# A change to a kernel

A Trainium2 kernel in raw Bass. Each change is traced through the code before it is run; then its result is given, and at the end why.

## The inputs

From the reference program:

~~~python
D_MODEL = 1024
BATCH = 1
SEQ = 2048
DEPTH = 1
DEC_BATCH = 8
DEC_SEQ = 8
PAST_LEN = 2048
PAGE_SIZE = 128
CONV_DIM = 1024
CONV_WIDTH = 3
N_HEADS = 8
N_KV_HEADS = 2
HEAD_DIM = 128
ATT_DIM = N_HEADS * HEAD_DIM
N_IDX_HEADS = 8
IDX_DIM = 64
TOPK_MAX = 256
Q_BLOCK = 128
EPS = 1e-6
NEG_INF = -1e30
kernel_name = "gated_conv_dsa_parallel_hybrid_step"
_drawn_inputs = setup_inputs
def setup_inputs(seed: int = 0) -> dict:
    key = jax.random.key(seed)
    ks = jax.random.split(key, 24)
    f32 = jnp.float32
    n_pages = PAST_LEN // PAGE_SIZE
    n_used = DEC_BATCH * n_pages
    n_phys = n_used + max(1, n_used // 4)
    p_cols = int(sum(_proj_sizes()))
    page_table = jax.random.permutation(ks[0], n_phys)[:n_used].reshape(DEC_BATCH, n_pages).astype(jnp.int32)
    nrm = lambda k, shape, s: jax.random.normal(k, shape, f32) * s
    return {
        "x_prompt": nrm(ks[1], (BATCH, SEQ, D_MODEL), 1.0),
        "x_sample": nrm(ks[2], (DEC_BATCH, DEC_SEQ, D_MODEL), 1.0),
        "c_prompt": nrm(ks[3], (BATCH, D_MODEL), 1.0),
        "c_sample": nrm(ks[4], (DEC_BATCH, D_MODEL), 1.0),
        "cache_k": nrm(ks[5], (DEPTH, n_phys, PAGE_SIZE, N_KV_HEADS, HEAD_DIM), 1.0),
        "cache_v": nrm(ks[6], (DEPTH, n_phys, PAGE_SIZE, N_KV_HEADS, HEAD_DIM), 1.0),
        "cache_kidx": nrm(ks[7], (DEPTH, n_phys, PAGE_SIZE, IDX_DIM), 1.0),
        "state_conv": nrm(ks[8], (DEPTH, DEC_BATCH, CONV_WIDTH - 1, CONV_DIM), 1.0),
        "page_table": page_table,
        "norm_g": 1.0 + nrm(ks[9], (DEPTH, D_MODEL), 0.05),
        "w_mod": nrm(ks[10], (DEPTH, D_MODEL, 3 * D_MODEL), 0.5 * D_MODEL ** -0.5),
        "b_mod": nrm(ks[11], (DEPTH, 3 * D_MODEL), 0.02),
        "w_in": nrm(ks[12], (DEPTH, D_MODEL, p_cols), D_MODEL ** -0.5),
        "conv_w": nrm(ks[13], (DEPTH, CONV_WIDTH, CONV_DIM), CONV_WIDTH ** -0.5),
        "q_norm": 1.0 + nrm(ks[14], (DEPTH, HEAD_DIM), 0.05),
        "k_norm": 1.0 + nrm(ks[15], (DEPTH, HEAD_DIM), 0.05),
        "w_proj_a": nrm(ks[16], (DEPTH, CONV_DIM, D_MODEL), CONV_DIM ** -0.5),
        "w_proj_b": nrm(ks[17], (DEPTH, ATT_DIM, D_MODEL), ATT_DIM ** -0.5),
        "w_out": nrm(ks[18], (DEPTH, D_MODEL, D_MODEL), D_MODEL ** -0.5),
    }
def setup_inputs(seed=0):
    import zlib
    import numpy as np
    out = dict(_drawn_inputs(seed))
    spreads = {}
    factors = {'cache_k': 6.474, 'cache_v': 5.188, 'cache_kidx': 5.534, 'q_norm': 8.0}
    for name, (base, spread) in spreads.items():
        noise = np.random.default_rng([zlib.crc32(name.encode()), seed]).standard_normal(out[name].shape)
        drawn = base * np.exp(spread * noise) if base else spread * noise
        out[name] = __import__('jax').numpy.asarray(drawn.astype(out[name].dtype))
    for name, factor in factors.items():
        out[name] = (out[name] * factor).astype(out[name].dtype)
    return out
~~~

## The kernel

This version passes the check below. Parts that the changes do not touch are left out, as marked.

~~~python
from contextlib import ExitStack
import numpy as np
import concourse.bass as bass
from concourse import mybir
F32, F32R = mybir.dt.float32, mybir.dt.float32r
BF16, F16 = mybir.dt.bfloat16, mybir.dt.float16
U32, I32 = mybir.dt.uint32, mybir.dt.int32
ALU = mybir.AluOpType
ACT = mybir.ActivationFunctionType
AX_X = mybir.AxisListType.X
P = 128
D = 1024
SEQ = 2048
NSEQ, NNEW = 8, 8
PAGE = 128
NPAGES = 16
PAST = NPAGES * PAGE
RUN = PAST // P
PER_PAGE = PAGE // RUN
HEADS, KV, HD = 8, 2, 128
IH, ID = 8, 64
# ... lines 22 to 24 left out
TILE = 512
TILES = SEQ // TILE
BLOCKS = TILE // P
KC = D // P
NS = NSEQ * NNEW
# ... lines 30 to 39 left out
WIDTH = _at
PROJ_A = [("ki", 0)] + [("k", h) for h in range(KV)] + [("v", h) for h in range(KV)] \
# ... lines 42 to 48 stand in the diff
NUMBER = {g: j for j, g in enumerate(GEMMS)}
def parts(t):
# ... lines 51 to 54 left out
    def __init__(self, sem, values, known, by=1):
        self.sem, self.values, self.known, self.by, self.n = sem, values, known, by, 0
    def mark(self, *event):
        self.n += self.by
        self.values[event] = self.n
        return self.sem, self.by
# ... lines 61 to 63 left out
    def at(self, *event):
        return self.sem, self.values[event] if self.known else 1
    def end(self):
        return self.sem, max(self.values.values(), default=1)
def program(nc, ins, outs, plan):
    known = bool(plan)
    ctx = ExitStack()
    def signal(name, by=1):
        return Signal(ctx.enter_context(nc.semaphore(name)), plan.setdefault(name, {}), known, by)
    banks = plan.setdefault("banks", {})
    def bank(*key):
        return banks[key] if known else 4
# ... lines 76 to 78 left out
        at = cursor[0]
# ... lines 80 to 82 left out
    def at(name, shape, dt, offset):
        return nc.alloc_sbuf_tensor_at(name, shape, dt, offset=offset)
# ... lines 85 to 87 left out
    rKT, rV, rKH, rKL = region(16384), region(16384), region(8192), region(8192)
    rH, rW, rB, rM, rS = region(32768), region(24576), region(32768), region(16384), region(32768)
    KT = at("KT", [P, KV, SEQ], F32, rKT)
# ... lines 91 to 107 left out
    AS = at("AS", [P, 8, TILE], F32, rB + 16384)
    BAH = at("BAH", [P, KC, TILE], F32R, rB)
# ... lines 110 to 115 stand in the diff
    BB = at("BB", [P, HEADS, TILE], F32, rM)
    SC = at("SC", [P, BLOCKS, SEQ], F32, rS)
    MGH = at("MGH", [P, KC, TILE], F32R, rS)
    MGL = at("MGL", [P, KC, TILE], F32R, rS + 16384)
    MW = [at(f"MW{i}", [P, KC, P], F32, rS + 4096 * i) for i in range(8)]
# ... lines 121 to 127 stand in the diff
    DG = [at(f"DG{i}", [P, 256], F32, rJ + 2048 + 1024 * i) for i in range(2)]
    GT = own("GT", [P, TILE], F16)
# ... lines 130 to 134 left out
    AM = own("AM", [P, KC, 9])
    WI = own("WI", [P, BLOCKS, IH])
# ... lines 137 to 142 stand in the diff
    EPSC = small(20, 1)
    LO, HI, MID, CNT, NEED, ABS = (small(24 + 6 * i, 5) for i in range(6))
# ... lines 145 to 160 left out
    sKT, sKIH, sKIL = (at("sKT", [P, KV, NS], F32, free_k[9]),
                       at("sKIH", [P, P], F32R, free_k[9] + 512), at("sKIL", [P, P], F32R, free_k[9] + 1024))
    sQI = at("sQI", [P, IH, NS], F32R, free_k[10])
    sWR = at("sWR", [P, NSEQ, IH, NNEW], F32, free_k[11])
# ... lines 165 to 184 left out
    SC0 = at("SC0", [P, BLOCKS, TILE], F32, rS)
    sST = at("sST", [P, RUN + 1, NS], F32, rS + 8192)
# ... lines 187 to 195 stand in the diff
    sPT = at("sPT", [P, RUN, P], F32, rT)
    sPTN = at("sPTN", [NS, P], F32, rT + 8192)
# ... lines 198 to 201 left out
    SCT = at("SCT", [P, KC, 9], F32, rM + 12288)
# ... lines 203 to 207 left out
    ps = [ctx.enter_context(nc.psum_tensor(f"ps{i}", [P, TILE], F32)) for i in range(8)]
# ... lines 209 to 212 left out
        signal(n) for n in ("biased", "conv_t", "conv_store", "constants_v", "xs_mod"))
    abs_values = plan.setdefault("abs_values", {})
    PAIRS = range(NSEQ // 2)
    PAGE_USES = [(what, 2 * u + e) for u in PAIRS for what in "kv" for e in range(2)]
    page_slot = lambda *use: PAGE_USES.index(use) % 3
# ... lines 218 to 223 stand in the diff
    ma_in = [signal(f"ma_in{i}", 16) for i in range(2)]
    xr_in = [signal(f"xr_in{i}", 16) for i in range(2)]
# ... lines 226 to 228 left out
    q_out = [signal(f"q_out{i}", 16) for i in range(2)]
    ma_out = [signal(f"ma_out{i}", 16) for i in range(2)]
    y_out = [signal(f"y_out{i}", 16) for i in range(2)]
    k_out, ki_out, v_out, s_out = (signal(n, 16) for n in ("k_out", "ki_out", "v_out", "s_out"))
# ... lines 233 to 239 stand in the diff
    product, evac = signal("product"), signal("evac")
    s_parts, s_parts_copy = signal("s_parts"), signal("s_parts_copy")
    aux_done, root, kt_ready, w8_ready, a_done = (
        signal(n) for n in ("aux_done", "root", "kt_ready", "w8_ready", "a_done"))
    idx_done, relu, scored, causal, mask = (signal(n) for n in ("idx_done", "relu", "scored", "causal", "mask"))
    kx_t, kx_high, kx_split, s_idx, s_sum, s_score_t = (
        signal(n) for n in ("kx_t", "kx_high", "kx_split", "s_idx", "s_sum", "s_score_t"))
    u_ready, taps, conv, ba_high, ba_ready, gate_mul = (
        signal(n) for n in ("u_ready", "taps", "conv", "ba_high", "ba_ready", "gate_mul"))
# ... lines 249 to 254 stand in the diff
    s_bx, s_bx_copy, s_kt, s_kt_copy, s_qk, s_logits, s_exp, s_pt, s_pt_copy, s_dg, s_pv, s_rb, s_attn, s_attn_z = (
# ... lines 256 to 261 stand in the diff
    def pieces(w):
        return [(c, min(TILE, w - c)) for c in range(0, w, TILE)]
    def weights(t, n, f):
        if n in ("pa", "pb", "wo"):
            src, col = ins[{"pa": "w_proj_a", "pb": "w_proj_b", "wo": "w_out"}[n]], f * P
# ... lines 267 to 272 stand in the diff
    p_use = lambda *use: PT_NUMBER[use]
# ... lines 274 to 277 left out
        before = p_use(t, u, c) - 3
# ... lines 279 to 287 left out
    def _(sp):
        def load_w(j):
            if j >= len(GEMMS):
                return
            if j >= 3:
                sp.wait_ge(*product.at(j - 3, last_part(GEMMS[j - 3][0])))
            sp.dma_start(WR[j % 3][:, :, :], weights(*GEMMS[j])).then_inc(*w_in_[j % 3].mark(j))
# ... lines 295 to 328 left out
        def store_a(t, i):
# ... lines 330 to 339 left out
            if n == "v":
                sp.wait_ge(*a_done.at(t, i, "P"))
                sp.dma_start(outs["v_prompt"][0, 0, r, f].rearrange("(b p) d -> p b d", p=P),
                             V[:, BLOCKS * t:BLOCKS * (t + 1), f * HD:(f + 1) * HD]).then_inc(*v_out.mark(t, f))
            if n == "q":
                sp.wait_ge(*a_done.at(t, i, "P"))
                sp.dma_start(q_scratch[t, :, f], QO[f % 2][:, :]).then_inc(*q_out[f % 2].mark(t, f))
            if t == 0 and n in ("k", "v") and f == 1:
                sp.wait_ge(*a_done.at(t, i, "S"))
                name, src = ("k_sample", sKO) if n == "k" else ("v_sample", sV)
                sp.dma_start(outs[name][0].rearrange("s t h d -> (s t) (h d)"), src[:, :]).then_inc(*s_out.mark(n))
# ... lines 351 to 356 stand in the diff
                         YO[f % 2][:, :, :]).then_inc(*y_out[f % 2].mark(t, f))
        for t in range(TILES):
# ... lines 359 to 365 left out
            for i in range(len(PROJ_B)):
                j = first + len(PROJ_A) + i
                if j + 3 not in AFTER_PAGES:
                    load_w(j + 3)
                n, f = GEMMS[j - 2][1:]
# ... lines 371 to 380 stand in the diff
                elif u == 0:
                    sp.wait_ge(*gate_mul.at(t, KC - 1, "P"))
                    sp.wait_ge(*ma_out[0].at(t, KC - 2))
                    sp.wait_ge(*q_out[0].at(t, 6))
# ... lines 385 to 392 stand in the diff
            for f in range(KC):
                if f >= 2:
                    sp.wait_ge(*merged.at(t, f - 2, "P"))
                else:
# ... lines 397 to 402 stand in the diff
                    sp.wait_ge(*y_sum.at(t, f - 2, "P"))
# ... lines 404 to 425 left out
    def _(act):
        def link(ins_):
            ins_.then_inc(*act_step.mark(act_step.n))
            act.wait_ge(act_step.sem, act_step.n)
        def split_high(j):
            if j < len(GEMMS):
                act.wait_ge(*w_in_[j % 3].at(j))
                act.activation(WH[j % 3][:, :, :], WR[j % 3][:, :, :], ACT.Copy).then_inc(*w_high.mark(j))
# ... lines 434 to 537 left out
        def evac_b(t, i, j):
            parts_out(t, j)
            n, f = PROJ_B[i]
            for p in parts(t):
# ... lines 542 to 568 left out
                elif n == "zb":
                    dst, func = (SZB if p == "P" else sSZB)[:, f, :], ACT.Silu
                else:
# ... lines 572 to 599 stand in the diff
                src = ps[bank("sst", c)][0:NS, :]
                if c < 4:
                    ins_ = act.activation(by_slot(sSC[:, 0:PAST])[:, 4 * c:4 * c + 4, :], src.rearrange("t (i q) -> t i q", i=4), ACT.Copy)
                else:
                    ins_ = act.activation(sSC[:, PAST:PAST + NS], src[:, 0:NS], ACT.Copy)
                ins_.then_inc(*s_bx_copy.mark("sc", c))
# ... lines 606 to 613 left out
        def sample_attention():
            for u in PAIRS:
# ... lines 616 to 621 left out
                for m, (e, kv, c) in enumerate(KEY_GROUPS):
# ... lines 623 to 627 left out
                    act.activation(sKPT[:, c * TILE:(c + 1) * TILE], ps[5 + m % 2][:, :], ACT.Copy).then_inc(*s_kt_copy.mark(u, m))
                act.wait_ge(*s_logits.at(u))
                act.activation(sL[:, :], sL[:, :], ACT.Exp, bias=NM[:, 0, 0:1], accum_out=SUM[:, 0, 0:1]).then_inc(*s_exp.mark(u))
                for c in range(5):
# ... lines 632 to 634 left out
                    else:
                        ins_ = act.activation(sPTN[:, :], ps[5][0:NS, 0:P], ACT.Copy)
# ... lines 637 to 642 stand in the diff
                    w = width(BLOCKS * t + UNITS[u][0])
                    for hh in range(2):
                        act.wait_ge(*row_max.at(t, u, hh))
# ... lines 646 to 648 left out
                        ins_.then_inc(*expd.mark(t, u, hh))
                if u >= 1:
                    v = u - 1
                    act.wait_ge(*rb.at(t, v))
# ... lines 653 to 658 stand in the diff
                        if on_act(c):
# ... lines 660 to 697 left out
        for t in range(TILES):
# ... lines 699 to 704 left out
                j += 1
# ... lines 706 to 713 stand in the diff
                n, f = PROJ_B[i]
# ... lines 715 to 717 left out
                if n == "uh" and f:
# ... lines 719 to 730 stand in the diff
                split_high(j + 2)
# ... lines 732 to 751 left out
    def _(pe):
        freed = {}
        count = [0]
        def claim(b):
            if b in freed:
                pe.wait_ge(*freed.pop(b))
        def aux(*key):
            b = 4 + count[0] % 4
            count[0] += 1
            banks[key] = b
            claim(b)
            return b
        def mm(out, lhsT, rhs, start=True, stop=True, **more):
            return pe.matmul(out, lhsT, rhs, start=start, stop=stop, **more)
        def turn(out, in_):
            n = in_.shape[0]
            a = in_.base_partition() if callable(in_.base_partition) else in_.base_partition
            return pe.transpose(out, in_, ident[a:a + n, a:a + n])
        pe.wait_ge(*constants.at("all"))
        pe.wait_ge(*rows_in.at("all"))
        turn(ps[4][:, 0:58], ROWS[:, :]).then_inc(*prep_t.mark("rows"))
# ... lines 773 to 776 left out
        for k in range(KC):
# ... lines 778 to 790 stand in the diff
        freed[7] = mod_ready.at("AM")
# ... lines 792 to 888 left out
        def index(t):
            for blk in index_blocks(t):
                for h in range(IH):
                    if h % 2 == 0:
                        pe.wait_ge(*a_done.at(t, PROJ_A.index(("qi", h // 2)), "P"))
                    for c, n in pieces(width(BLOCKS * t + blk)):
# ... lines 895 to 897 left out
                        mm(ps[b][:, 0:n], q, KIL[:, c:c + n], False, True).then_inc(*idx_done.mark(t, blk, h, c))
# ... lines 899 to 930 stand in the diff
            b = aux("sidx", s, c)
            for pg in range(4):
                out = ps[b][:, pg * NS:(pg + 1) * NS]
                q = sQI[:, :, s * NNEW:(s + 1) * NNEW]
                mm(out, sKPH[n % 2][:, pg * P:(pg + 1) * P], q, True, False)
                ins_ = mm(out, sKPL[n % 2][:, pg * P:(pg + 1) * P], q, False, True)
            ins_.then_inc(*s_idx.mark(s, c))
            freed[b] = s_sum.at(s, c)
        def sample_attention():
            for u in PAIRS:
# ... lines 941 to 947 left out
                def turn_page(m):
                    e, kv, c = KEY_GROUPS[m]
# ... lines 950 to 998 left out
                mm(ps[7][:, P:2 * P], ones[:, :], DG[0][:, 0:P], skip_group_check=True).then_inc(*s_rb.mark(u))
                freed[7] = s_attn.at(u)
# ... lines 1001 to 1015 stand in the diff
            blk, pr = UNITS[u]
# ... lines 1017 to 1048 left out
        def turn_y(t, f, j):
            for p in parts(t):
                b = aux("y", t, f, p)
                if p == "P":
                    pe.wait_ge(*evac.at(j, p))
                    for blk in range(BLOCKS):
                        ins_ = turn(ps[b][:, blk * P:(blk + 1) * P], T[1 + f % 2][:, blk * P:(blk + 1) * P])
                else:
                    pe.wait_ge(*gated.at(f))
                    ins_ = turn(ps[b][0:NS, 0:P], sYT[f % 2][:, :])
# ... lines 1059 to 1065 stand in the diff
            for i in range(len(PROJ_A)):
                products(j)
                if i:
                    after_a(t, i - 1, j - 1)
                if i >= 2:
                    turn_keys(t, i - 2)
# ... lines 1072 to 1081 stand in the diff
            head_logits(t, 0)
            for u in range(len(UNITS)):
# ... lines 1084 to 1106 left out
    def _(dve):
        def link(ins_):
            ins_.then_inc(*dve_step.mark(dve_step.n))
            dve.wait_ge(dve_step.sem, dve_step.n)
# ... lines 1111 to 1133 left out
        def norm(t):
            for p in parts(t):
# ... lines 1136 to 1150 left out
                        ins_ = dve.tensor_scalar(XN[:, b, :], XN[:, b, :], r1[:, b:b + 1], None, ALU.mult)
                else:
# ... lines 1153 to 1159 stand in the diff
            dve.tensor_tensor(AM[:, :, :], AM[:, :, :], COL[:, 0:8].unsqueeze(2).to_broadcast([P, 8, 9]), ALU.mult
                              ).then_inc(*mod_ready.mark("AM"))
        def modulate(t):
            for k in range(KC):
                dve.wait_ge(*x_mod.at(t, k))
                if t and k == 0:
                    dve.wait_ge(*product.at(len(GEMMS) // TILES * t - KC - 1, last_part(t - 1)))
                dve.tensor_copy(HTH[:, k, :], T[3 + k % 2][:, :]).then_inc(*h_high.mark(t, k, "P"))
            if t == 0:
                dve.wait_ge(*x_t.at(t, "S"))
                v4 = lambda ap: ap.rearrange("p (k s t) -> p k s t", k=KC, s=NSEQ)
# ... lines 1171 to 1175 left out
                dve.tensor_copy(sHTH[:, :, :], T[0][:, :].rearrange("p (k t) -> p k t", k=KC)).then_inc(*h_high.mark(t, "S"))
        def item_a(t, i, j):
            n, f = PROJ_A[i]
            for p in parts(t):
# ... lines 1180 to 1183 left out
                if n == "ki":
                    dve.wait_ge(*evac.at(j, p))
                    hi, lo = (KIH, KIL) if prompt else (sKIH, sKIL)
                    cols = [slice(t * TILE, (t + 1) * TILE)] if prompt else [slice(0, NS), slice(NS, 2 * NS)]
# ... lines 1188 to 1259 left out
        def weigh(t):
            for blk in index_blocks(t):
                runs = pieces(width(BLOCKS * t + blk))
                for h in range(IH):
                    for c, n in runs:
# ... lines 1265 to 1270 left out
                        if h == 0:
                            dve.tensor_scalar(dst, x, w, None, ALU.mult).then_inc(*scored.mark(r))
                        else:
                            dve.wait_ge(*scored.at(r - len(runs)))
                            dve.scalar_tensor_tensor(dst, x, w, dst, ALU.mult, ALU.add).then_inc(*scored.mark(r))
        def sample_index():
# ... lines 1277 to 1283 stand in the diff
                dve.tensor_reduce(sST[:, 4 * c:4 * c + 4, s * NNEW:(s + 1) * NNEW],
                                  rl.rearrange("p (g h t) -> p g t h", g=4, h=IH), AX_X, ALU.add).then_inc(*s_sum.mark(s, c))
            for s in range(NSEQ):
                for c in range(4):
                    n = 4 * s + c
# ... lines 1289 to 1302 stand in the diff
            if t == 0:
# ... lines 1304 to 1307 left out
            if t == 0:
                link(dve.memset(ABS[:, :], 1.0))
                link(dve.memset(CNT[:, :], 0.0))
                dve.wait_ge(*s_bx_copy.at("sc", 4))
# ... lines 1312 to 1369 left out
        def mask_logits(t, u):
            blk, pr = UNITS[u]
# ... lines 1372 to 1377 left out
                    ins_ = dve.tensor_tensor_reduce(LP[:, u % 2, hh, c:c + n], ps[bank("qk", t, u, hh, c)][:, 0:n],
                                                    scores(t)[:, blk, c:c + n], 1.0, -3e38, ALU.add, ALU.max,
                                                    PM[:, u % 2, hh, x:x + 1])
# ... lines 1381 to 1384 left out
        def finish(t, u):
            blk, pr = UNITS[u]
# ... lines 1387 to 1390 left out
        def attend(t):
# ... lines 1392 to 1395 left out
            for u in range(len(UNITS)):
# ... lines 1397 to 1406 left out
                for c in range((n + 1) // 2):
# ... lines 1408 to 1412 left out
                    dve.tensor_copy(T[p_slot(t, u, c)][:, 0:m], ps[bank("tr", t, u, c)][:, 0:m]).then_inc(*p_copy.mark(t, u, c))
# ... lines 1414 to 1416 left out
        def merge(t, f, j):
            for p in parts(t):
# ... lines 1419 to 1424 stand in the diff
                link(dve.tensor_tensor(x, x, T[1 + f % 2][:, :] if p == "P" else sMA[:, f, :], ALU.add))
                dve.tensor_copy((MGH if p == "P" else sMGH)[:, f, :], x).then_inc(*merged.mark(t, f, p))
        def residual(t, f):
            for p in parts(t):
                dve.wait_ge(*y_t.at(t, f, p))
                b = bank("y", t, f, p)
                if p == "P":
# ... lines 1432 to 1434 left out
                    dve.tensor_tensor(YO[f % 2][:, :, :].rearrange("p b d -> p (b d)"), ps[b][:, :],
                                      XR[f % 2][:, :, :].rearrange("p b d -> p (b d)"), ALU.add).then_inc(*y_sum.mark(t, f, p))
# ... lines 1437 to 1440 left out
        def gate_sample(f, j):
# ... lines 1442 to 1451 stand in the diff
            j = len(GEMMS) // TILES * t
# ... lines 1453 to 1478 left out
    def _(pool):
        def link(ins_):
            ins_.then_inc(*pool_step.mark(pool_step.n))
            pool.wait_ge(pool_step.sem, pool_step.n)
# ... lines 1483 to 1488 left out
        def split_low(j):
            if j < len(GEMMS):
                pool.wait_ge(*w_high.at(j))
                pool.tensor_tensor(WL[j % 3][:, :, :], WR[j % 3][:, :, :], WH[j % 3][:, :, :].bitcast(F32), ALU.subtract
                                   ).then_inc(*w_split.mark(j))
# ... lines 1494 to 1496 left out
        def gather_index_keys(s):
            if s == 0:
                pool.wait_ge(*table_row.at())
                pool.wait_ge(*mod_mm.at(23))
            if s >= 2:
                pool.wait_ge(*kx_dup.at(s - 2))
            gather(sKR[s % 2][:, :, :].rearrange("p i d -> p (i d)"), ins["cache_kidx"][0], s, kx_in[s % 2].mark(s))
# ... lines 1504 to 1521 left out
        def fill_future(t):
# ... lines 1523 to 1531 left out
            if t == 0:
                pool.wait_ge(dve_step.sem, abs_values[t, "S"] if known else 1)
                new = sSC[:, PAST:PAST + NS]
# ... lines 1535 to 1562 left out
        def branch_low(f):
            for p in parts(t):
                pool.wait_ge(*ba_high.at(t, f, p))
                if p == "P":
                    pool.tensor_tensor(BAL[:, f, :], T[0][:, :], BAH[:, f, :].bitcast(F32), ALU.subtract).then_inc(*ba_ready.mark(t, f, p))
# ... lines 1568 to 1570 left out
        def gate_a(f, j):
            for p in parts(t):
                pool.wait_ge(*evac.at(j, p))
# ... lines 1574 to 1585 stand in the diff
                pool.tensor_tensor(BBL[:, k, :], BB[:, k, :], BBH[:, k, :].bitcast(F32), ALU.subtract).then_inc(*bb_ready.mark(t, k, "P"))
                if t == 0:
                    pool.wait_ge(*bb_high.at(t, k, "S"))
                    pool.tensor_tensor(sBBL[:, k, :], sBB[:, k, :], sBBH[:, k, :].bitcast(F32), ALU.subtract
                                       ).then_inc(*bb_ready.mark(t, k, "S"))
        def merge_low(t, f):
            for p in parts(t):
# ... lines 1593 to 1595 left out
                pool.tensor_tensor(lo[:, f, :], x, hi[:, f, :].bitcast(F32), ALU.subtract).then_inc(*mg_ready.mark(t, f, p))
# ... lines 1597 to 1603 left out
        for t in range(TILES):
            j = len(GEMMS) // TILES * t
# ... lines 1606 to 1618 stand in the diff
                    conv_input(f, j)
# ... lines 1620 to 1623 left out
                if n == "za" and f == KC - 1:
# ... lines 1625 to 1639 stand in the diff
                merge_low(t, f)
# ... lines 1641 to 1668 left out
~~~

## The check

Each version is built for the chip and then run in the instruction-level simulator with its race detector on. The run must end, and the outputs must be finite and agree with the reference within bounds. A version can fail by a data race, a semaphore race, a deadlock, NaN or inf, wrong values, a read of memory that it has not written, or a refusal by the build. The simulator fills memory that was never written with NaN and refuses most reads of bytes that still belong to an earlier tile.

## Change 1, to the kernel above

~~~diff
--- before.py
+++ after.py
@@ -42,7 +42,7 @@
     + [("q", h) for h in range(HEADS)] + [("qi", i) for i in range(IH // 2)]
 PROJ_B = [(n, f) for f in range(KC) for n in ("uh", "uc", "ub", "za")] \
     + [(n, f) for f in range(KC) for n in ("ga", "pa")] \
-    + [("zb", f) for f in range(KC)] + [("gb", f) for f in range(KC)]
+    + [("gb", f) for f in range(KC)] + [("zb", f) for f in range(KC)]
 OUT_B = [("pb", f) for f in range(KC)]
 OUT_Y = [("wo", f) for f in range(KC)]
 GEMMS = [(t, n, f) for t in range(TILES) for n, f in PROJ_A + PROJ_B + OUT_B + OUT_Y]
@@ -110,6 +110,8 @@
     BAL = at("BAL", [P, KC, TILE], F32R, rB + 16384)
     SZB = at("SZB", [P, KC, TILE], F32, rB)
     GB = at("GB", [P, KC, TILE], F32, rB + 16384)
+    KLOW = at("KLOW", [P, KV, SEQ], F32R, rKT)
+    KHIGH = at("KHIGH", [P, KV, SEQ], F32R, rB + 16384)
     XR = [at(f"XR{i}", [P, BLOCKS, P], F32, rB + 16384 + 2048 * i) for i in range(2)]
     YO = [at(f"YO{i}", [P, BLOCKS, P], F32, rB + 20480 + 2048 * i) for i in range(2)]
     QI = at("QI", [P, IH, TILE], F32R, rM)
@@ -121,7 +123,9 @@
     U = own("U", [P, TILE + 2])
     rT = region(5 * 2048)
     T = [at(f"T{i}", [P, TILE], F32, rT + 2048 * i) for i in range(5)]
-    QL = [at(f"QL{i}", [P, 2, P], F32, rT + 3 * 2048 + 1024 * i) for i in range(2)]
+    QU = [at(f"QU{i}", [P, 2, P], F32, rT + 3 * 2048 + 2048 * i) for i in range(2)]
+    QLOW = [at(f"QLOW{i}", [P, 2, P], F32R, rT + 3 * 2048 + 2048 * i) for i in range(2)]
+    QHIGH = [at(f"QHIGH{i}", [P, 2, P], F32R, rT + 3 * 2048 + 1024 + 2048 * i) for i in range(2)]
     rJ = region(4224)
     JUNK = at("JUNK", [P, PAST + NS], BF16, rJ)
     RB = [at(f"RB{i}", [P, 256], F32, rJ + 1024 * i) for i in range(2)]
@@ -137,6 +141,7 @@
     HALO = own("HALO", [P, KC, 2])
     SMALL = own("SMALL", [P, 96])
     PFX = own("PFX", [P, TILE])
+    MROW = [PFX, T[1]]
     def small(a, n):
         return SMALL[:, a:a + n]
     SS, SV, RT, R1, R2 = small(0, 4), small(4, 4), small(8, 4), small(12, 4), small(16, 4)
@@ -187,9 +192,9 @@
     sSC = at("sSC", [NS, PAST + NS], F32, rS + 8192 + 4352)
     sBX = at("sBX", [P, PAST + NS], F32, rS + 8192 + 4352 + 8448)
     sKR = [at(f"sKR{i}", [P, RUN, ID], F32, rS + 8192 + 4352 + 8448 + 4096 * i) for i in range(2)]
-    sKX = [at(f"sKX{i}", [P, RUN, P], F32, rB + 8192 * i) for i in range(2)]
-    sKPH = [at(f"sKPH{i}", [P, TILE], F32R, rB + 16384 + 4096 * i) for i in range(2)]
-    sKPL = [at(f"sKPL{i}", [P, TILE], F32R, rB + 18432 + 4096 * i) for i in range(2)]
+    sKX = [at(f"sKX{i}", [P, RUN, P], F32, rM + 8192 * i) for i in range(2)]
+    sKPH = [at(f"sKPH{i}", [P, TILE], F32R, rS + 8192 + 4352 + 4096 * i) for i in range(2)]
+    sKPL = [at(f"sKPL{i}", [P, TILE], F32R, rS + 8192 + 4352 + 2048 + 4096 * i) for i in range(2)]
     sPG = [at(f"sPG{i}", [P, RUN, KV * HD], F32, a) for i, a in enumerate((rH, rH + 16384, rW))]
     sKPT = at("sKPT", [P, PAST], F32, rW + 16384)
     sL = at("sL", [P, PAST + NS], F32, rM)
@@ -218,6 +223,8 @@
     KEY_GROUPS = [(e, kv, c) for e in range(2) for kv in range(KV) for c in range(4)]
     first_row = lambda e, kv: 64 * e + 32 * kv
     by_slot = lambda row: row.rearrange("t (q i) -> t i q", i=RUN)
+    SAMPLE_ITEMS = NSEQ * 4 // 2
+    sample_groups = lambda i: [divmod(n, 4) for n in (2 * i, 2 * i + 1)] if 0 <= i < SAMPLE_ITEMS else []
     AFTER_PAGES = range(len(PROJ_A) + len(PROJ_B), len(PROJ_A) + len(PROJ_B) + 3)
     w_in_ = [signal(f"w_in{i}", 16) for i in range(3)]
     q_in = [signal(f"q_in{i}", 16) for i in range(2)]
@@ -233,7 +240,7 @@
     constants = signal("constants")
     dve_step, pool_step, act_step = signal("dve_step"), signal("pool_step"), signal("act_step")
     silu_c, prep_t, prep_c = signal("silu_c"), signal("prep_t"), signal("prep_c")
-    mod_mm, mod_ready = signal("mod_mm"), signal("mod_ready")
+    mod_mm, mod_row, mod_t, mod_ready = signal("mod_mm"), signal("mod_row"), signal("mod_t"), signal("mod_ready")
     sumsq, var, root_x, rstd, xnorm = (signal(n) for n in ("sumsq", "var", "root_x", "rstd", "xnorm"))
     x_t, x_mod, h_high, h_ready = (signal(n) for n in ("x_t", "x_mod", "h_high", "h_ready"))
     w_high, w_split = signal("w_high"), signal("w_split")
@@ -249,6 +256,9 @@
     qk, logits, row_max, expd, diag, p_t, p_copy, p_copy_a, pv, rb, rb_copy, attn, attn_z = (
         signal(n) for n in ("qk", "logits", "row_max", "expd", "diag", "p_t", "p_copy", "p_copy_a", "pv", "rb",
                             "rb_copy", "attn", "attn_z"))
+    k_high, k_split, k_whole = (signal(n) for n in ("k_high", "k_split", "k_whole"))
+    q_high, q_split = signal("q_high"), signal("q_split")
+    gb_out, gb_in = signal("gb_out", 16), [signal(f"gb_in{i}", 16) for i in range(2)]
     bb_high, bb_ready = signal("bb_high"), signal("bb_ready")
     merged, mg_high, mg_ready = signal("merged"), signal("mg_high"), signal("mg_ready")
     gated, y_t, y_sum = signal("gated"), signal("y_t"), signal("y_sum")
@@ -256,6 +266,7 @@
         signal(n) for n in ("s_bx", "s_bx_copy", "s_kt", "s_kt_copy", "s_qk", "s_logits", "s_exp", "s_pt",
                             "s_pt_copy", "s_dg", "s_pv", "s_rb", "s_attn", "s_attn_z"))
     q_scratch = nc.dram_tensor("q_scratch", [TILES, P, HEADS, TILE], F32).ap()
+    gb_scratch = nc.dram_tensor("gb_scratch", [TILES, KC, P, TILE], F32).ap()
     ma_scratch = nc.dram_tensor("ma_scratch", [TILES, KC, P, TILE], F32).ap()
     def width(i):
         return (i + 1) * P
@@ -267,6 +278,8 @@
         else:
             src, col = ins["w_in"], OFFSET[n] + f * P
         return src[0].rearrange("(k p) n -> p k n", p=P)[:, :, col:col + P]
+    key_quarter = lambda t, f: (f // 4, slice(f % 4 * (t + 1) * P, (f % 4 + 1) * (t + 1) * P))
+    key_quarters = lambda n, f: {1: [0], 2: [1], 3: [2], 4: [3], 5: [4], 6: [5], 7: [6, 7]}.get(f, []) if n == "zb" else []
     UNITS = [(b, pr) for b in range(BLOCKS) for pr in range(HEADS // 2)]
     PT_USES = [(t, u, c) for t in range(TILES) for u, (b, pr) in enumerate(UNITS) for c in range((BLOCKS * t + b + 2) // 2)]
     PT_NUMBER = {use: n for n, use in enumerate(PT_USES)}
@@ -351,6 +364,8 @@
             if t == 0 and n == "ki":
                 sp.wait_ge(*a_done.at(t, i, "S"))
                 sp.dma_start(outs["kidx_sample"][0].rearrange("s t d -> (s t) d"), sKIO[:, :]).then_inc(*s_out.mark(n))
+        def load_gate(t, f):
+            sp.dma_start(GB[:, f, :], gb_scratch[t, f]).then_inc(*gb_in[f % 2].mark(t, f))
         def store_y(t, f):
             sp.wait_ge(*y_sum.at(t, f, "P"))
             sp.dma_start(outs["y_prompt"][0, t * TILE:(t + 1) * TILE, f * P:(f + 1) * P].rearrange("(b p) d -> p b d", p=P),
@@ -371,10 +386,10 @@
                 if n == "pa":
                     sp.wait_ge(*gate_mul.at(t, f, "P"))
                     sp.dma_start(ma_scratch[t, f], T[3 + f % 2][:, :]).then_inc(*ma_out[f % 2].mark(t, f))
-            if t == 0:
-                sp.wait_ge(*s_rb.at(PAIRS[-1]))
-                for j in AFTER_PAGES:
-                    load_w(j)
+                n, f = GEMMS[j - 1][1:]
+                if n == "gb":
+                    sp.wait_ge(*evac.at(j - 1, "P"))
+                    sp.dma_start(gb_scratch[t, f], GB[:, f, :]).then_inc(*gb_out.mark(t, f))
             for u, (b, pr) in enumerate(UNITS):
                 if u >= 2:
                     sp.wait_ge(*qk.at(t, u - 2))
@@ -385,8 +400,15 @@
                     sp.wait_ge(*q_out[1].at(t, 7))
                     if t == 0:
                         sp.wait_ge(*s_attn.at(PAIRS[-1]))
-                sp.dma_start(QL[u % 2][:, :, :], q_scratch[t, :, 2 * pr:2 * pr + 2, b * P:(b + 1) * P]
+                sp.dma_start(QU[u % 2][:, :, :], q_scratch[t, :, 2 * pr:2 * pr + 2, b * P:(b + 1) * P]
                              ).then_inc(*q_in[u % 2].mark(t, u))
+                if (t, u) == (0, 1):
+                    sp.wait_ge(*s_rb.at(PAIRS[-1]))
+                    for j in AFTER_PAGES:
+                        load_w(j)
+            sp.wait_ge(*(k_whole.at(t) if t + 1 < TILES else qk.at(t, len(UNITS) - 1)))
+            load_gate(t, 0)
+            load_gate(t, 1)
             if t + 1 < TILES:
                 load_x(t + 1)
             j = first + len(PROJ_A) + len(PROJ_B)
@@ -397,6 +419,8 @@
                     sp.wait_ge(*pv.at(t, len(UNITS) - 1))
                     sp.wait_ge(*ma_out[f].at(t, KC - 2 + f))
                 sp.dma_start(T[1 + f % 2][:, :], ma_scratch[t, f]).then_inc(*ma_in[f % 2].mark(t, f))
+                if f >= 2:
+                    load_gate(t, f)
                 load_w(j + f + 3)
             for f in range(KC):
                 if f >= 2:
@@ -572,28 +596,21 @@
                     dst, func = (GB if p == "P" else sGB)[:, f, :], ACT.Sigmoid
                 act.activation(dst, src, func).then_inc(*evac.mark(j, p))
         def duplicate(s):
-            if s == 0:
-                act.wait_ge(*q_out[0].at(0, HEADS - 2))
-                act.wait_ge(*q_out[1].at(0, HEADS - 1))
-                act.wait_ge(*k_out.at(0, 1))
-                act.wait_ge(*ki_out.at(0))
-                act.wait_ge(*a_done.at(0, len(PROJ_A) - 1, "S"))
             if s < NSEQ:
                 act.wait_ge(*kx_in[s % 2].at(s))
                 if s >= 2:
                     act.wait_ge(*kx_t.at(s - 2, 3))
                 act.activation(sKX[s % 2][:, :, :].rearrange("p i (c d) -> p i c d", c=2),
                                sKR[s % 2][:, :, :].unsqueeze(2).to_broadcast([P, RUN, 2, ID]), ACT.Copy).then_inc(*kx_dup.mark(s))
-        def sample_keys():
-            duplicate(0)
-            for s in range(NSEQ):
-                duplicate(s + 1)
-                for c in range(4):
-                    n = 4 * s + c
-                    act.wait_ge(*kx_t.at(s, c))
-                    if n >= 2:
-                        act.wait_ge(*s_idx.at((n - 2) // 4, (n - 2) % 4))
-                    act.activation(sKPH[n % 2][:, :], ps[bank("kx", s, c)][:, :], ACT.Copy).then_inc(*kx_high.mark(s, c))
+        def sample_keys(i):
+            if i % 2 == 0 and i < SAMPLE_ITEMS:
+                duplicate(i // 2 + 1)
+            for s, c in sample_groups(i):
+                n = 4 * s + c
+                act.wait_ge(*kx_t.at(s, c))
+                if n >= 2:
+                    act.wait_ge(*s_idx.at(*divmod(n - 2, 4)))
+                act.activation(sKPH[n % 2][:, :], ps[bank("kx", s, c)][:, :], ACT.Copy).then_inc(*kx_high.mark(s, c))
         def sample_scores_out():
             for c in range(5):
                 act.wait_ge(*s_score_t.at(c))
@@ -637,6 +654,14 @@
                     ins_.then_inc(*s_pt_copy.mark(u, c))
                 act.wait_ge(*s_rb.at(u))
                 act.activation(RB[0][:, 0:P], ps[7][:, P:2 * P], ACT.Copy).then_inc(*rb_copy.mark("S", u))
+        def key_high(t, f):
+            kv, cols = key_quarter(t, f)
+            if f == 0:
+                act.wait_ge(*gb_out.at(t, KC - 1))
+            act.activation(KHIGH[:, kv, cols], KT[:, kv, cols], ACT.Copy).then_inc(*k_high.mark(t, f))
+        def query_high(t, u):
+            act.wait_ge(*q_in[u % 2].at(t, u))
+            act.activation(QHIGH[u % 2][:, :, :], QU[u % 2][:, :, :], ACT.Copy).then_inc(*q_high.mark(t, u))
         def attend(t):
             for u in range(len(UNITS) + 1):
                 if u < len(UNITS):
@@ -653,6 +678,10 @@
                     if v >= 2:
                         act.wait_ge(*attn.at(t, v - 2))
                     act.activation(RB[v % 2][:, :], ps[6 + v % 2][:, 256:512], ACT.Copy).then_inc(*rb_copy.mark(t, v))
+                if u + 2 < len(UNITS):
+                    query_high(t, u + 2)
+                if t == 0 and u in (4, 5):
+                    split_high(AFTER_PAGES[u - 4])
                 if u < len(UNITS):
                     n = BLOCKS * t + UNITS[u][0] + 1
                     for c in range((n + 1) // 2):
@@ -706,8 +735,7 @@
             root_a(t, len(PROJ_A) - 1)
             index_relu(t)
             if t == 0:
-                sample_keys()
-                sample_scores_out()
+                duplicate(0)
             for i in range(len(PROJ_B)):
                 if j + 2 not in AFTER_PAGES:
                     split_high(j + 2)
@@ -719,12 +747,21 @@
                     branch_high(f - 1)
                 if n == "za" and f == KC - 1:
                     branch_high(f)
+                for quarter in key_quarters(n, f):
+                    key_high(t, quarter)
+                if t == 0:
+                    sample_keys(i)
+                    if i == SAMPLE_ITEMS + 2:
+                        sample_scores_out()
                 j += 1
+            if t:
+                query_high(t, 0)
+                query_high(t, 1)
             masks(t)
             if t == 0:
                 sample_attention()
-                split_high(AFTER_PAGES[0])
-                split_high(AFTER_PAGES[1])
+                query_high(t, 0)
+                query_high(t, 1)
             attend(t)
             attn_high(t)
             for f in range(KC):
@@ -778,13 +815,25 @@
             ins_ = turn(ps[5][:, 9 * k:9 * k + 9], C9[:, k * P:(k + 1) * P])
         ins_.then_inc(*prep_t.mark("c"))
         pe.wait_ge(*prep_c.at("c"))
-        def modulation(fs):
-            for f in fs:
+        def modulation(g):
+            b = g % 3
+            claim(b)
+            for f in range(4 * g, 4 * g + 4):
                 pe.wait_ge(*mw_in[f % 8].at(f))
                 for k in range(KC):
-                    ins_ = mm(ps[7 if f < 16 else 3][:, 9 * f:9 * f + 9], MW[f % 8][:, k, :], SCT[:, k, :], k == 0, k == KC - 1)
+                    ins_ = mm(ps[b][0:9, (f % 4) * P:(f % 4 + 1) * P], SCT[:, k, :], MW[f % 8][:, k, :], k == 0, k == KC - 1)
                 ins_.then_inc(*mod_mm.mark(f))
-        modulation(range(16))
+            freed[b] = mod_row.at(g)
+        def turn_modulation(g):
+            pe.wait_ge(*mod_row.at(g))
+            for f in range(4 * g, 4 * g + 4):
+                ins_ = turn(ps[7 if f < 16 else 3][:, 9 * f:9 * f + 9], MROW[g % 2][0:9, (f % 4) * P:(f % 4 + 1) * P])
+            ins_.then_inc(*mod_t.mark(g))
+        for g in range(4):
+            modulation(g)
+            if g:
+                turn_modulation(g - 1)
+        turn_modulation(3)
         freed[4] = prep_c.at("rows")
         freed[5] = prep_c.at("c")
         freed[6] = prep_c.at("state")
@@ -899,32 +948,32 @@
                         freed[b] = relu.at(relus[0])
                         relus[0] += 1
         relus = [0]
-        def sample_index():
-            for s in range(NSEQ):
+        def sample_index(i):
+            for s, c in sample_groups(i - 1):
+                sample_logits(s, c)
+            for s, c in sample_groups(i):
                 pe.wait_ge(*kx_dup.at(s))
-                for c in range(4):
-                    b = aux("kx", s, c)
-                    for pg in range(4):
-                        ins_ = turn(ps[b][:, pg * P:(pg + 1) * P], sKX[s % 2][:, 4 * c + pg, :])
-                    ins_.then_inc(*kx_t.mark(s, c))
-                    freed[b] = kx_split.at(s, c)
-                    if c:
-                        sample_logits(s, c - 1)
-                sample_logits(s, 3)
-            b = aux("snew")
-            mm(ps[b][:, :], sKIH[:, :], sQI[:, :, :].rearrange("p h t -> p (h t)"), True, False)
-            mm(ps[b][:, :], sKIL[:, :], sQI[:, :, :].rearrange("p h t -> p (h t)"), False, True).then_inc(*s_idx.mark("new"))
-            freed[b] = s_sum.at("new")
-            for c in range(5):
-                b = aux("sst", c)
-                pe.wait_ge(*s_sum.at("new"))
-                for pg in range(4 if c < 4 else 1):
-                    if c < 4:
-                        ins_ = turn(ps[b][0:NS, pg * P:(pg + 1) * P], sST[:, 4 * c + pg, :])
-                    else:
-                        ins_ = turn(ps[b][0:NS, 0:NS], sST[0:NS, NPAGES, :])
-                ins_.then_inc(*s_score_t.mark(c))
-                freed[b] = s_bx_copy.at("sc", c)
+                b = aux("kx", s, c)
+                for pg in range(4):
+                    ins_ = turn(ps[b][:, pg * P:(pg + 1) * P], sKX[s % 2][:, 4 * c + pg, :])
+                ins_.then_inc(*kx_t.mark(s, c))
+                freed[b] = kx_split.at(s, c)
+            if i == SAMPLE_ITEMS:
+                b = aux("snew")
+                mm(ps[b][:, :], sKIH[:, :], sQI[:, :, :].rearrange("p h t -> p (h t)"), True, False)
+                mm(ps[b][:, :], sKIL[:, :], sQI[:, :, :].rearrange("p h t -> p (h t)"), False, True).then_inc(*s_idx.mark("new"))
+                freed[b] = s_sum.at("new")
+            if i == SAMPLE_ITEMS + 2:
+                for c in range(5):
+                    b = aux("sst", c)
+                    pe.wait_ge(*s_sum.at("new"))
+                    for pg in range(4 if c < 4 else 1):
+                        if c < 4:
+                            ins_ = turn(ps[b][0:NS, pg * P:(pg + 1) * P], sST[:, 4 * c + pg, :])
+                        else:
+                            ins_ = turn(ps[b][0:NS, 0:NS], sST[0:NS, RUN, :])
+                    ins_.then_inc(*s_score_t.mark(c))
+                    freed[b] = s_bx_copy.at("sc", c)
         def sample_logits(s, c):
             n = 4 * s + c
             pe.wait_ge(*kx_split.at(s, c))
@@ -1001,15 +1050,19 @@
         ring = {"qk": 0, "tr": 0}
         def head_logits(t, u):
             blk, pr = UNITS[u]
-            pe.wait_ge(*q_in[u % 2].at(t, u))
+            if u == 0:
+                pe.wait_ge(*k_split.at(t, KC - 1))
+            pe.wait_ge(*q_split.at(t, u))
             for hh in range(2):
                 for c, n in pieces(width(BLOCKS * t + blk)):
                     b = ring["qk"] % 3
                     ring["qk"] += 1
                     banks["qk", t, u, hh, c] = b
                     claim(b)
-                    ins_ = mm(ps[b][:, 0:n], QL[u % 2][:, hh, :], KT[:, pr // 2, c:c + n])
-                    ins_.then_inc(*qk.mark(t, u, hh, c))
+                    out = ps[b][:, 0:n]
+                    mm(out, QHIGH[u % 2][:, hh, :], KHIGH[:, pr // 2, c:c + n], True, False)
+                    mm(out, QHIGH[u % 2][:, hh, :], KLOW[:, pr // 2, c:c + n], False, False)
+                    mm(out, QLOW[u % 2][:, hh, :], KHIGH[:, pr // 2, c:c + n], False, True).then_inc(*qk.mark(t, u, hh, c))
                     freed[b] = logits.at(t, u, hh, c)
             qk.values[t, u] = qk.n
         def head_values(t, u):
@@ -1059,7 +1112,10 @@
                 ins_.then_inc(*y_t.mark(t, f, p))
                 freed[b] = y_sum.at(t, f, p)
         turn_x(0)
-        modulation(range(16, 24))
+        modulation(4)
+        modulation(5)
+        turn_modulation(4)
+        turn_modulation(5)
         freed[3] = mod_ready.at("gate")
         for t in range(TILES):
             j = len(GEMMS) // TILES * t
@@ -1072,10 +1128,10 @@
                 j += 1
             after_a(t, len(PROJ_A) - 1, j - 1)
             index(t)
-            if t == 0:
-                sample_index()
             for i in range(len(PROJ_B)):
                 products(j)
+                if t == 0:
+                    sample_index(i)
                 j += 1
             if t == 0:
                 sample_attention()
@@ -1153,7 +1209,7 @@
                     ins_ = dve.tensor_scalar(sXN[:, :], sXN[:, :], r1, None, ALU.mult)
                 ins_.then_inc(*xnorm.mark(t, p))
         def modulation_ready():
-            dve.wait_ge(*mod_mm.at(15))
+            dve.wait_ge(*mod_t.at(3))
             link(dve.tensor_tensor(MOD[:, 0:16, :], ps[7][:, 0:144].rearrange("p (f c) -> p f c", c=9),
                                    COL[:, 8:24].unsqueeze(2).to_broadcast([P, 16, 9]), ALU.add))
             link(dve.tensor_scalar(AM[:, :, :], MOD[:, 8:16, :], 1.0, None, ALU.add))
@@ -1277,7 +1333,7 @@
             def weigh_pages(s, c):
                 n = 4 * s + c
                 dve.wait_ge(*s_idx.at(s, c))
-                rl = T[1 + n % 4][:, 0:4 * NS]
+                rl = PFX[:, 4 * NS * (n % 2):4 * NS * (n % 2 + 1)]
                 link(dve.scalar_tensor_tensor(
                     rl.rearrange("p (g x) -> p g x", g=4), ps[bank("sidx", s, c)][:, 0:4 * NS].rearrange("p (g x) -> p g x", g=4), 0.0,
                     sWR[:, s, :, :].rearrange("p h t -> p (h t)").unsqueeze(1).to_broadcast([P, 4, NS]), ALU.max, ALU.mult))
@@ -1289,14 +1345,15 @@
                     dve.wait_ge(*kx_high.at(s, c))
                     dve.tensor_tensor(sKPL[n % 2][:, :], ps[bank("kx", s, c)][:, :], sKPH[n % 2][:, :].bitcast(F32), ALU.subtract
                                       ).then_inc(*kx_split.mark(s, c))
-                    if c:
-                        weigh_pages(s, c - 1)
-                weigh_pages(s, 3)
+                    if (s, c) != (0, 0):
+                        weigh_pages(*divmod(4 * s + c - 1, 4))
+            weigh_pages(NSEQ - 1, 3)
             dve.wait_ge(*s_idx.at("new"))
+            dve.wait_ge(*s_sum.at(NSEQ - 1, 3))
             v4 = lambda ap: ap.rearrange("p (h s t) -> p h s t", h=IH, s=NSEQ)
-            link(dve.tensor_scalar(T[1][:, :], ps[bank("snew")][:, :], 0.0, None, ALU.max))
-            link(dve.tensor_tensor(v4(T[1][:, :]), v4(T[1][:, :]), sWR[:, :, :, :].rearrange("p s h t -> p h s t"), ALU.mult))
-            dve.tensor_reduce(sST[0:NS, NPAGES, :], T[1][0:NS, :].rearrange("p (h t) -> p t h", h=IH), AX_X, ALU.add
+            link(dve.tensor_scalar(PFX[:, :], ps[bank("snew")][:, :], 0.0, None, ALU.max))
+            link(dve.tensor_tensor(v4(PFX[:, :]), v4(PFX[:, :]), sWR[:, :, :, :].rearrange("p s h t -> p h s t"), ALU.mult))
+            dve.tensor_reduce(sST[0:NS, NPAGES, :], PFX[0:NS, :].rearrange("p (h t) -> p t h", h=IH), AX_X, ALU.add
                               ).then_inc(*s_sum.mark("new"))
         def select(t):
             rows = [(scores(t)[:, b, 0:width(BLOCKS * t + b)], P, b, b) for b in index_blocks(t)]
@@ -1419,6 +1476,8 @@
                 x = (T if p == "P" else sT)[3 + f % 2][:, :]
                 gate = (GB if p == "P" else sGB)[:, f, :]
                 dve.wait_ge(*evac.at(j, p))
+                if p == "P":
+                    dve.wait_ge(*gb_in[f % 2].at(t, f))
                 link(dve.tensor_tensor(x, x, gate, ALU.mult))
                 if p == "P":
                     dve.wait_ge(*ma_in[f % 2].at(t, f))
@@ -1442,10 +1501,20 @@
             dve.wait_ge(*evac.at(j, "S"))
             dve.tensor_tensor(s3(sYT[f % 2][:, :]), s3(sYT[f % 2][:, :]),
                               MOD[:, 16 + f, 1:9].unsqueeze(2).to_broadcast([P, NSEQ, NNEW]), ALU.mult).then_inc(*gated.mark(f))
+        def modulation_row(g):
+            dve.wait_ge(*mod_mm.at(4 * g + 3))
+            if g >= 2:
+                dve.wait_ge(*mod_t.at(g - 2))
+            dve.tensor_copy(MROW[g % 2][0:9, :], ps[g % 3][0:9, :]).then_inc(*mod_row.mark(g))
+        modulation_row(0)
         norm(0)
+        for g in range(1, 4):
+            modulation_row(g)
         modulation_ready()
         modulate(0)
-        dve.wait_ge(*mod_mm.at(23))
+        modulation_row(4)
+        modulation_row(5)
+        dve.wait_ge(*mod_t.at(5))
         dve.tensor_tensor(MOD[:, 16:24, :], ps[3][:, 144:216].rearrange("p (f c) -> p f c", c=9),
                           COL[:, 24:32].unsqueeze(2).to_broadcast([P, 8, 9]), ALU.add).then_inc(*mod_ready.mark("gate"))
         for t in range(TILES):
@@ -1574,12 +1643,26 @@
                 tt = T if p == "P" else sT
                 g, x = tt[1 + f % 2][:, :], tt[3 + f % 2][:, :]
                 pool.tensor_tensor(x if p == "P" else sMA[:, f, :], x, g, ALU.mult).then_inc(*gate_mul.mark(t, f, p))
-        def attn_gate(t):
-            for u, (blk, pr) in enumerate(UNITS):
-                pool.wait_ge(*attn.at(t, u))
-                x = BB[:, 2 * pr:2 * pr + 2, blk * P:(blk + 1) * P]
-                pool.tensor_tensor(x, x, SZB[:, 2 * pr:2 * pr + 2, blk * P:(blk + 1) * P], ALU.mult
-                                   ).then_inc(*attn_z.mark(t, UNITS[u]))
+        def key_low(t, f):
+            kv, cols = key_quarter(t, f)
+            pool.wait_ge(*k_high.at(t, f))
+            pool.tensor_tensor(KLOW[:, kv, cols], KT[:, kv, cols], KHIGH[:, kv, cols].bitcast(F32), ALU.subtract
+                               ).then_inc(*k_split.mark(t, f))
+        def whole_keys(t):
+            pool.wait_ge(*qk.at(t, len(UNITS) - 1))
+            for f in range(KC):
+                kv, cols = key_quarter(t, f)
+                ins_ = pool.tensor_tensor(KT[:, kv, cols], KLOW[:, kv, cols].bitcast(F32), KHIGH[:, kv, cols].bitcast(F32), ALU.add)
+            ins_.then_inc(*k_whole.mark(t))
+        def query_low(t, u):
+            pool.wait_ge(*q_high.at(t, u))
+            pool.tensor_tensor(QLOW[u % 2][:, :, :], QU[u % 2][:, :, :], QHIGH[u % 2][:, :, :].bitcast(F32), ALU.subtract
+                               ).then_inc(*q_split.mark(t, u))
+        def attn_gate(t, u):
+            blk, pr = UNITS[u]
+            pool.wait_ge(*attn.at(t, u))
+            x = BB[:, 2 * pr:2 * pr + 2, blk * P:(blk + 1) * P]
+            pool.tensor_tensor(x, x, SZB[:, 2 * pr:2 * pr + 2, blk * P:(blk + 1) * P], ALU.mult).then_inc(*attn_z.mark(t, UNITS[u]))
         def attn_low(t):
             for k in range(KC):
                 pool.wait_ge(*bb_high.at(t, k, "P"))
@@ -1606,13 +1689,12 @@
             for i in range(len(PROJ_A)):
                 split_low(j + 2)
                 j += 1
-            if t == 0:
-                for s in range(2, NSEQ):
-                    gather_index_keys(s)
             for i in range(len(PROJ_B)):
                 if j + 2 not in AFTER_PAGES:
                     split_low(j + 2)
-                if i == 1:
+                if t == 0 and i % 2 and i // 2 + 2 < NSEQ:
+                    gather_index_keys(i // 2 + 2)
+                if i == (SAMPLE_ITEMS + 3 if t == 0 else 1):
                     fill_future(t)
                 n, f = PROJ_B[i]
                 if n == "uc":
@@ -1625,15 +1707,27 @@
                     branch_low(f)
                 if n == "pa":
                     gate_a(f, j)
+                for quarter in key_quarters(n, f):
+                    key_low(t, quarter)
                 j += 1
             if t == 0:
                 for n in range(len(PAGE_USES)):
                     gather_pages(n)
-                split_low(AFTER_PAGES[0])
-                split_low(AFTER_PAGES[1])
+            query_low(t, 0)
+            query_low(t, 1)
+            if t == 0:
                 pool.wait_ge(*s_attn.at(PAIRS[-1]))
                 pool.tensor_tensor(sBB[:, :, :], sBB[:, :, :], sSZB[:, :, :], ALU.mult).then_inc(*s_attn_z.mark())
-            attn_gate(t)
+            for u in range(len(UNITS)):
+                if u + 2 < len(UNITS):
+                    query_low(t, u + 2)
+                if t == 0 and u in (4, 5):
+                    split_low(AFTER_PAGES[u - 4])
+                if u:
+                    attn_gate(t, u - 1)
+                if u == len(UNITS) - 2 and t + 1 < TILES:
+                    whole_keys(t)
+            attn_gate(t, len(UNITS) - 1)
             attn_low(t)
             for f in range(KC):
                 split_low(j + 2)
~~~

### Trace

1. The hunks, in order.
- PROJ_B: `gb` (items 48–55) now precedes `zb` (56–63).
- KLOW aliases KT. KHIGH lies at rB+16384, over BAL, AS, GB, XR and YO.
- QU/QLOW lie at rT+6144+2048i and QHIGH at rT+7168+2048i; they replace QL.
- MROW is PFX and T[1].
- sKX moves to rM. sKPH/sKPL move into sSC's bytes in rS.
- New signals are mod_row, mod_t, k_high, k_split, k_whole, q_high, q_split, gb_out and gb_in. gb_scratch is a new DRAM tensor.
- SP stores and reloads GB, loads QU, and issues the AFTER_PAGES weights at (t,u)=(0,1).
- ACT has `duplicate`, `sample_keys(i)`, `key_high` and `query_high`.
- PE has the transposed modulation, `sample_index(i)` and three-term logits.
- DVE uses PFX for sample weighing, adds a gb_in wait and adds `modulation_row`.
- Pool has `key_low`, `whole_keys`, `query_low` and `attn_gate` per unit, with gathers and `fill_future` moved.

2. Does GB overwrite BAL too early? `pa` f=7 is item 47 and `gb` f=0 is item 48. ACT's gb evacuation follows the gb product. The Trainium skill's TensorE page states that matmuls start and complete in program order, so every `pa` read of BAL is over. Closed.

3. GB to KHIGH. KV*SEQ*4 = 16384 bytes, so KHIGH ends exactly at rB+32768. `gb_out` gains 16 per store, 8 per tile, and `key_high` f=0 waits for `gb_out.at(t, KC - 1)`, which is 128(t+1). That is the total of all stores issued so far, so no mixture of partial completions can meet it. The reload waits for `k_whole`, or on the last tile for the last `qk`. Both follow k_split, k_high and hence gb_out, so DRAM and SBUF are ordered.

4. Key pieces. For t=0 the quarters are 128 columns, for t=3 they are 512. f//4 selects kv, and quarters 0–7 are all issued, two of them at zb 7. `head_logits` u=0 waits for the last k_split. `whole_keys` runs after the last qk and adds low and high back into KT before the next tile. The pool reaches it at u=14, having issued `query_low(t,15)` at u=13, so qk 15 does not depend on a later pool instruction. The in-place subtraction and addition use identical element positions. Closed.

5. Modulation. Groups g=0..5 use banks 0,1,2,0,1,2, and each claim waits for the mod_row of three groups before. Output is [9,512] F32, 2048 bytes, one bank. The four column groups in it run one after another, so a later `start` does not break an earlier finished sum. The turns read nine partitions with `ident[0:9,0:9]`. `mod_t.at(3)` precedes the read of bank 7, and `mod_t.at(5)` that of bank 3. MROW reuse waits for mod_t(g-2).
Could SP hold norm's x load behind MW loads that need mod_row(1)? The loading order is left out, so this gives no finding.

6. Sample index memory. sKX0 and sKX1 fill rM bytes 0–16383, where QI was. `duplicate(0)` follows `index_relu(t)` in ACT order, whose idx_done waits cover QI's reads. SCT's last readers, modulation(4) and (5), are earlier on PE. sKPH/sKPL span rS+12544 to rS+20736, and sKR begins at rS+20992. sSC is written after `s_score_t`, which follows every sample logit. Closed.

7. Removed waits in `duplicate`. The a_done "S" wait stood before PE reads of sQI. PE still waits for `kx_split`, a DVE increment after DVE's tile-A work. Which engine writes sQI is left out. The q_out, k_out and ki_out waits protected rB staging from sKX, which is no longer there. No finding on printed lines.

8. Sample pipeline. For i=0, groups (0,0) and (0,1) are turned. For i=1 their logits come first, then (0,2) and (0,3). At i=16 the last logits and "snew" are issued, and at i=18 the "sst" turns. ACT empties "sst" at i=18, and the pool waits in `fill_future` at i=19, having issued `split_low` for those products. No cycle appears. `rl` alternates between PFX halves, and "new" waits for the final s_sum. Whether DVE has convolution work after `sample_index` is left out.

9. QU against T, byte for byte. T[i] lies at rT+2048i. QU[0] and QHIGH[0] cover T[3]. QU[1] and QHIGH[1] lie at rT+8192 to rT+10240, which is T[4]. The old QL[0] and QL[1], at rT+6144 and rT+7168, both lay inside T[3].

10. Who still reads T[4]? SP stores each `pa` result with `sp.dma_start(ma_scratch[t, f], T[3 + f % 2][:, :]).then_inc(*ma_out[f % 2].mark(t, f))`. For f=7 the source is T[4] and the signal is ma_out[1]. Does SP wait for that completion before writing QU[1]? The u==0 branch waits for `gate_mul.at(t, KC - 1, "P")`, `ma_out[0].at(t, KC - 2)`, `q_out[0].at(t, 6)` and `q_out[1].at(t, 7)`. `ma_out[0]` covers f=6, that is T[3]. `gate_mul` covers the pool's write of T[4], not the store's read. At u==1 no branch applies, so `sp.dma_start(QU[u % 2][:, :, :], ...)` is issued at once. The wait `ma_out[f].at(t, KC - 2 + f)`, which for f=1 names (t,7), stands only in the later ma_in loop.

11. Can another chain order it? At t=0, `s_attn.at(PAIRS[-1])` follows sample attention, whose sPTN also lies on T[4]; the ACT lines before that write are left out, so t=0 may be ordered. That wait is under `if t == 0`. For t=1, SP's new waits between the store (item 49) and QU[1] are products through `load_w` and gb evacuations. A gb evacuation writes GB, not T[4], and needs no T[4] slot. The printed lines give no path from ma_out[1](1,7) to QU[1].

12. Does the shared SP queue order the two? The Trainium skill's DMA page says completion is not FIFO per issuing engine, and that nothing orders DMAs across the 16 engines. By that page, the order that a kernel author has is the completion semaphore. So the store's read of T[4] and the load's write of T[4] are unordered at t=1, however far apart they are in time.

13. Remaining places. QU[u] for u≥2 waits for qk(u-2), the end of QHIGH/QLOW reads. q_split follows q_high, which follows q_in. The AFTER_PAGES splits at u=4,5 on ACT and pool follow loads issued at (0,1). Precision of three-term F32R logits is near F32, and KT rebuilt from high and low loses little. No earlier certain fault appears.

14. Weighing: sample, key and gate transfers are ordered on the printed lines. The move of the second query buffer from T[3] to T[4] gained no wait for the last `pa` store on ma_out[1]. It is first met at t=1, or at t=0 if sample attention has no such wait. The forecast is a data race between the ma_scratch store and the QU[1] load, with doubt left for hidden ordering.

Verdict before the run: it fails with a data race (chance of passing: 27 in 100).

### Result

The version passed the check.

## Why change 1 passed

A near version failed with a semaphore race:

~~~text
SemaphoreRace: DVE (I-27368) waits for semaphore $211 gb_in0 >= 16, which can be met by SP (I-525) (incremented it to 16) and also by SP (I-532) (incremented it to 32): on hardware the wait may pass after either.
~~~

From that version to this one:

~~~diff
--- before.py
+++ after.py
@@ -420,6 +420,6 @@
                     sp.wait_ge(*ma_out[f].at(t, KC - 2 + f))
                 sp.dma_start(T[1 + f % 2][:, :], ma_scratch[t, f]).then_inc(*ma_in[f % 2].mark(t, f))
-                if f + 2 < KC:
-                    load_gate(t, f + 2)
+                if f >= 2:
+                    load_gate(t, f)
                 load_w(j + f + 3)
             for f in range(KC):
~~~

The new risk is `gb_in`: two semaphores serve eight gate reloads per tile. In the near version, `load_gate(t, f + 2)` runs at f=0 with no wait on tile 0's first merge. Only even f use `gb_in0`, so the message's SP increments to 16 and 32 on it are its first two loads, `load_gate(0, 0)` and `load_gate(0, 2)`, both possibly in flight at DVE's `dve.wait_ge(*gb_in[f % 2].at(t, f))`. The rule behind the message, whose hazard the Trainium skill's DMA page describes: an increment that a wait does not count must be ordered after the wait or after the increments that it counts.

Here `if f >= 2: load_gate(t, f)` stands behind `sp.wait_ge(*merged.at(t, f - 2, "P"))`. DVE marks `merged` only after its `gb_in` wait for f-2, so each semaphore has one unconsumed load.

The other risk, QU[1] over T[4], is closed by a chain. ACT's `key_high` at `zb` 1 waits for `gb_out.at(t, KC - 1)` before its later `split_high`. SP's `load_w` at item 60 waits for product 60, which needs that split, so QU loads follow all gate stores. That DMA page says a later descriptor's completion on an engine's queue means earlier ones have finished reading. Gate and `ma_scratch` stores share SP's queue and shape. Whether the simulator uses this rule is not shown.

On a chip. No chip run of this version is shown, and a pass in the simulator leaves that open.

The trace in hindsight. Step 11 went wrong. It named products through `load_w`, then claimed "The printed lines give no path from ma_out[1](1,7) to QU[1]", assuming a product wait reaches no DMA. It did not follow product 60 back: its weights are split by ACT's `split_high(j + 2)` at item 58, after `key_high(t, 0)` at item 57 and its line `act.wait_ge(*gb_out.at(t, KC - 1))`. This path exists in every tile, t=0 included, so step 14's doubt about t=0 falls too.

Step 12 quoted only half of the rule: a completed later data descriptor does not prove an earlier write, but does prove an earlier read on the same engine's queue. The store of T[4] is the read that matters.

Step 3 tested the mixture question for `gb_out` only. No step tested `gb_in`, where the near version failed; `merged.at(t, f - 2, "P")` before `load_gate(t, f)` closes it in print. Step 14's second-buffer race is not present in the passing version.

To carry over. When prefetched DMAs alternate between two semaphores, check that each load is issued only after the consumer has passed its wait on the previous load of that semaphore, or after that previous load's increments have all arrived. Before calling a reused store source unordered, follow product waits back through the weight splits to any DMA semaphore that an engine awaited.
